# A change to a kernel

A Trainium2 kernel in Tile for eight cores. Each change is traced through the code before it is run; then its result is given, and at the end why.

## The inputs

From the reference program:

~~~python
D_MODEL = 1024
BATCH = 1
SEQ = 1024
DEPTH = 2
N_MIXERS = 2
N_ATTN_LAYERS = (DEPTH + 1) // 2
N_MLSTM_LAYERS = DEPTH // 2
ATTN_HEADS = 16
ATTN_HEAD_DIM = D_MODEL // ATTN_HEADS
DILATION_PATTERNS = ((128, 1), (512, 4), (2048, 16))
N_GROUPS = len(DILATION_PATTERNS)
ATTN_GROUP_WIDTH = ATTN_HEADS * ATTN_HEAD_DIM
ATTN_IN_WIDTH = 3 * N_GROUPS * ATTN_GROUP_WIDTH
REL_BUCKETS = 32
REL_MAX_DISTANCE = 2048
MLSTM_HEADS = 4
MLSTM_V_DIM = D_MODEL // MLSTM_HEADS
MLSTM_QK_DIM = MLSTM_V_DIM // 2
MLSTM_CHUNK = 64
CONV_WIDTH = 4
MLSTM_QK_WIDTH = 2 * MLSTM_HEADS * MLSTM_QK_DIM
MLSTM_VW = MLSTM_HEADS * MLSTM_V_DIM
MLSTM_IN_WIDTH = MLSTM_QK_WIDTH + MLSTM_VW + D_MODEL + 2 * MLSTM_HEADS
D_FF = 4 * D_MODEL
EPS = 1e-6
kernel_name = "hybrid_dilated_attn_mlstm_trunk"
_drawn_inputs = setup_float32
def setup_float32(seed: int = 0) -> dict:
    key = jax.random.key(0)
    ks = jax.random.split(key, 20)
    f32 = jnp.float32
    res_scale = (2.0 * DEPTH) ** -0.5
    nrm = lambda k, shape, sc: jax.random.normal(k, shape, f32) * sc
    f_bias = jnp.linspace(3.0, 6.0, MLSTM_HEADS, dtype=f32)
    gate_bias = jnp.concatenate([
        nrm(ks[9], (N_MLSTM_LAYERS, MLSTM_HEADS), 0.1),
        f_bias[None] + nrm(ks[10], (N_MLSTM_LAYERS, MLSTM_HEADS), 0.1)], axis=-1)
    return {
        "x": nrm(ks[0], (BATCH, SEQ, D_MODEL), 1.0),
        "mixer_norm": 1.0 + nrm(ks[1], (DEPTH, D_MODEL), 0.02),
        "mlp_norm": 1.0 + nrm(ks[2], (DEPTH, D_MODEL), 0.02),
        "rel_bias": nrm(ks[3], (REL_BUCKETS, N_GROUPS, ATTN_HEADS), 0.5),
        "attn_w_in": nrm(ks[4], (N_ATTN_LAYERS, D_MODEL, ATTN_IN_WIDTH), D_MODEL ** -0.5),
        "attn_q_gain": 1.0 + nrm(ks[5], (N_ATTN_LAYERS, N_GROUPS, ATTN_HEAD_DIM), 0.02),
        "attn_k_gain": 1.0 + nrm(ks[6], (N_ATTN_LAYERS, N_GROUPS, ATTN_HEAD_DIM), 0.02),
        "attn_w_out": nrm(ks[7], (N_ATTN_LAYERS, ATTN_GROUP_WIDTH, D_MODEL), ATTN_GROUP_WIDTH ** -0.5 * res_scale),
        "mlstm_w_in": nrm(ks[8], (N_MLSTM_LAYERS, D_MODEL, MLSTM_IN_WIDTH), D_MODEL ** -0.5),
        "mlstm_gate_bias": gate_bias,
        "mlstm_conv_w": nrm(ks[11], (N_MLSTM_LAYERS, CONV_WIDTH, MLSTM_QK_WIDTH), CONV_WIDTH ** -0.5),
        "mlstm_conv_b": nrm(ks[12], (N_MLSTM_LAYERS, MLSTM_QK_WIDTH), 0.02),
        "mlstm_out_gain": 1.0 + nrm(ks[13], (N_MLSTM_LAYERS, MLSTM_HEADS, MLSTM_V_DIM), 0.02),
        "mlstm_w_out": nrm(ks[14], (N_MLSTM_LAYERS, MLSTM_VW, D_MODEL), MLSTM_VW ** -0.5 * res_scale),
        "mlp_w_in": nrm(ks[15], (DEPTH, D_MODEL, D_FF), D_MODEL ** -0.5),
        "mlp_w_out": nrm(ks[16], (DEPTH, D_FF, D_MODEL), D_FF ** -0.5 * res_scale),
    }
def setup_float32(seed=0):
    import zlib
    import numpy as np
    out = dict(_drawn_inputs(seed))
    spreads = {}
    factors = {'mixer_norm': 7.587,
     'mlp_norm': 3.364,
     'attn_q_gain': 8.0,
     'attn_k_gain': 8.0,
     'mlstm_conv_b': 200.0,
     'mlstm_out_gain': 186.36}
    for name, (base, spread) in spreads.items():
        noise = np.random.default_rng([zlib.crc32(name.encode()), seed]).standard_normal(out[name].shape)
        drawn = base * np.exp(spread * noise) if base else spread * noise
        out[name] = __import__('jax').numpy.asarray(drawn.astype(out[name].dtype))
    for name, factor in factors.items():
        out[name] = (out[name] * factor).astype(out[name].dtype)
    return out
def setup_inputs():
    return {k: jnp.asarray(v).astype(jnp.bfloat16) for k, v in setup_float32(0).items()}
~~~

## The kernel

This version passes the check below. Parts that the changes do not touch are left out, as marked.

~~~python
import math
import numpy as np
import ml_dtypes
import concourse.bass as bass
from concourse import mybir
F16 = mybir.dt.float16
BF16 = mybir.dt.bfloat16
F32 = mybir.dt.float32
ACT = mybir.ActivationFunctionType
ALU = mybir.AluOpType
X = mybir.AxisListType.X
GROUPS = [list(range(8))]
NEG = -1.0e30
EPS = 1e-6
PATTERNS = ((128, 1), (512, 4), (2048, 16))
NRING, NLATE, GATE = 10, 3, 27
DIL = (1, 4, 8)
def input_shard_spec():
    return {"rel_bias": (None, None, ("core_a", "core_b", "hbm"))}
def _bucket(dist):
    d = np.maximum(dist.astype(np.float32), np.float32(1.0))
    large = 16 + (np.log(d / np.float32(16)) / np.float32(math.log(2048 / 16)) * np.float32(16)).astype(np.int32)
    large = np.minimum(large, 31)
    return np.where(dist < 16, dist, large)
# ... lines 25 to 44 left out
    for g, (_, dil) in enumerate(PATTERNS):
# ... lines 46 to 69 left out
class K:
    def __init__(self, tc, ins, outs):
        self.tc, self.nc, self.ins, self.out = tc, tc.nc, ins, outs[0]
    def ps(self, shape=(128, 512), dt=F32, name="ps"):
        return self.psum.tile(list(shape), dt, name=name, tag="b")
    def wchunk(self, src):
# ... lines 76 to 81 left out
        t = pool.tile([128, 4096], BF16, name="wch", tag="wch")
# ... lines 83 to 88 left out
    def spdma(self, **kw):
        return self.tc.keep_in_program_order(self.nc.sync.dma_start(**kw))
    def gate(self, src, tag):
        gd = self.nc.dram_tensor("gate_d" + tag, list(src.shape), src.dtype)
        self.spdma(out=gd[:, :], in_=src)
    def plan_ring(self):
        i = self.ins
        kp = lambda m: m.rearrange("(k p) n -> p k n", p=128)
        wo0 = i["attn_w_out"][0].rearrange("(R h i j) n -> h R i (j n)", R=8, h=2, i=16)
        wm, wo1 = i["mlstm_w_in"][0], i["mlstm_w_out"][0]
        w1 = lambda l: [kp(i["mlp_w_in"][l, :, c * 512:(c + 1) * 512]) for c in range(8)]
        w2r = [kp(i["mlp_w_out"][0, c * 512:(c + 1) * 512, :]) for c in range(8)]
        w2c = [kp(i["mlp_w_out"][1, c * 1024:(c + 1) * 1024, n * 512:(n + 1) * 512]) for n in range(2) for c in range(4)]
        self.ring = [wo0[0], wo0[1]] + w1(0) + w2r + [kp(wm[:, c * 512:(c + 1) * 512]) for c in (1, 2, 3, 0, 4, 5)] + \
                    [kp(wo1[:, c * 512:(c + 1) * 512]) for c in range(2)] + w1(1) + w2c
        self.issued, self.taken, self.gated = [], 0, True
    def issue(self, upto):
        while len(self.issued) < min(upto, len(self.ring)):
            self.issued.append(self.wchunk(self.ring[len(self.issued)]))
    def take(self, a):
        self.issue(min(self.taken + NRING + NLATE, GATE if self.gated else 99))
        t = self.issued[self.taken]
        self.taken += 1
        return t[:].rearrange("p (a b) -> p a b", a=a)
    def groups(self, W):
        return [(0, 3), (3, 3), (6, 2)] if W > 128 else [(0, 4), (4, 2), (6, 2)]
    def accs(self, W, name):
        return [self.ps((128, n, W), F32, name) for _, n in self.groups(W)]
    def residual(self, g, acc, scale, xres, xnew):
        m0, n = g
        self.nc.vector.scalar_tensor_tensor(out=xnew[:, m0:m0 + n, :], in0=acc[:], scalar=scale, in1=xres[:, m0:m0 + n, :], op0=ALU.mult, op1=ALU.add)
    def norm(self, x, W, gcol, lnb, hT, mask=None):
# ... lines 121 to 123 left out
        for i, (m0, n) in enumerate(gs):
            sq = p.tile([128, 4, W], BF16, name="nsq", tag="nsq", bufs=3)
# ... lines 126 to 128 left out
        ln = p.tile([128, W], F32, name="nln", tag="nln2", bufs=1)
        nc.scalar.activation(out=ln[:], in_=ssp[:], func=ACT.Ln, scale=1.0 / 1024, bias=self.eps[:, 0:1])
        rs = p.tile([128, W], F32, name="nrs", tag="nrs2", bufs=1)
# ... lines 132 to 136 left out
    def mlp_up(self, hT, W):
        nc, p = self.nc, self.mp
        hid = p.tile([128, 32 * 131], F16, name="hid", tag="hid", bufs=1)[:, 0:32 * W].rearrange("p (a b) -> p a b", a=32)
        for c in range(8):
# ... lines 141 to 151 left out
            for e in range(2):
                r = p.tile([128, 2, W], F16, name="mrelu", tag="mrelu", bufs=4)
# ... lines 154 to 159 left out
        gs, ac = self.groups(W), self.accs(W, "m2")
# ... lines 161 to 170 left out
    def mlp1(self, hT, xres):
        tc, nc, p = self.tc, self.nc, self.mp
        x3t = p.tile([128, 1024], F32, name="x3t", tag="go", bufs=1)
# ... lines 174 to 182 left out
        with tc.collective(replica_groups=GROUPS, shared_outs=[flat[:, 0:8192].bitcast(BF16)], sems=4) as cc:
            for n in range(2):
                ws = [self.take(8) for _ in range(4)]
                def mm(c, e):
                    for k in range(8):
                        nc.tensor.matmul(acs[2 * n + e][:], hid[:, c * 8 + k, :], ws[c][:, k, e * 256:e * 256 + 256], start=(c == 0 and k == 0), stop=(c == 3 and k == 7))
# ... lines 189 to 192 left out
                for e in range(2):
# ... lines 194 to 196 left out
                    xo = p.tile([128, 256], BF16, name="xo", tag="xo", bufs=4)
# ... lines 198 to 202 left out
    def attention(self):
        tc, nc, ins, ap = self.tc, self.nc, self.ins, self.ap
        pid = self.pid
        C = self.C
        x = ins["x"]
        qk = {}
        va = [ap.tile([128, 24, 128], F16, name=f"va{h}") for h in range(2)]
        ball = ap.tile([128, 12, 256], BF16, name="ball")
        for g in range(3):
            for w in range(2):
                for h in range(2):
                    qk[g, w, h] = ap.tile([128, 1024], F16, name=f"qk{g}{w}{h}")
        e2 = ap.tile([128, 8, 128], BF16, name="e2")
        oh = ap.tile([33, 6, 384], BF16, name="oh")
        rb = ap.tile([33, 6], BF16, name="rb")
        bp = tc.sbuf_pool(name="bp", bufs=1, reuse_waits="tile")
        bpool = bp.__enter__()
        wq = bpool.tile([128, 9, 8, 128], BF16, name="wq")
        xT = bpool.tile([128, 8, 1024], F16, name="xT")
# ... lines 222 to 224 left out
        nc.gpsimd.dma_start(out=rb[0:32, :], in_=ins["rel_bias"].rearrange("b g h -> b (g h)"))
        nc.gpsimd.dma_start(out=oh[:].rearrange("p a b -> p (a b)"), in_=C["oh"][:, :])
        self.late_consts()
        xst = [ep.tile([128, 1024], BF16, name=f"xst{i}") for i in range(8)]
        wsrc = ins["attn_w_in"][0].rearrange("(k p) (b c n) -> p b k c n", p=128, b=9, c=8)
        def loadx(i):
            nc.sync.dma_start(out=xst[i][:], in_=x[0, i * 128:(i + 1) * 128, :])
        def loadw(b):
            nc.sync.dma_start(out=wq[:, b, :, :], in_=wsrc[:, b, :, bass.ds(pid, 1), :].rearrange("p k c n -> p k (c n)"))
# ... lines 234 to 241 left out
        D = {}
        def sumsq(i):
            sa = ep.tile([128, 1], F32, name="xsa", tag="xsa", bufs=4)
            sb = ep.tile([128, 1], F32, name="xsb", tag="xsb", bufs=4)
            nc.scalar.activation(out=va[0][:, 0:4, :], in_=xst[i][:, 0:512].rearrange("p (a b) -> p a b", a=4), func=ACT.Square, accum_out=sa[:])
            nc.vector.tensor_tensor_reduce(out=va[1][:, 0:4, :].rearrange("p a b -> p (a b)"), in0=xst[i][:, 512:1024], in1=xst[i][:, 512:1024],
                                           scale=1.0 / 1024, scalar=EPS, op0=ALU.mult, op1=ALU.add, accum_out=sb[:])
            return sa, sb
        def diag(i, ss):
            ln = ep.tile([128, 1], F32, name="nln", tag="nln", bufs=4)
            rs = ep.tile([128, 1], F32, name="nrs", tag="nrs", bufs=4)
            nc.scalar.activation(out=ln[:], in_=ss[0][:], func=ACT.Ln, scale=1.0 / 1024, bias=ss[1][:, 0:1])
            nc.scalar.activation(out=rs[:], in_=ln[:], func=ACT.Exp, scale=-0.5)
            D[i] = ep.tile([128, 128], F16, name="xD", tag="xD", bufs=8)
            nc.vector.tensor_scalar(out=D[i][:], in0=self.id16[:], scalar1=rs[:, 0:1], scalar2=None, op0=ALU.mult)
        def evict(k, half, t):
            o, g = xT[:, k, half * 512:(half + 1) * 512], self.vecT[:, k:k + 1]
            if k % 2 == 0:
                nc.scalar.activation(out=o, in_=t[:], func=ACT.Copy, scale=g)
            else:
                nc.vector.tensor_scalar(out=o, in0=t[:], scalar1=g, scalar2=None, op0=ALU.mult)
        def xtrans(t, k, i):
            nc.tensor.matmul(t[:, (i % 4) * 128:(i % 4 + 1) * 128], xst[i][:, k * 128:(k + 1) * 128], D[i][:], start=True, stop=True)
        with tc.manual_schedule(engines={nc.vector.engine, nc.scalar.engine}):
            for i in range(4):
                diag(i, sumsq(i))
# ... lines 268 to 272 left out
            for k in range(7):
                xtrans(tiles[k], k, 3)
            tiles.append(self.ps(name="xtp"))
            for i in range(4):
                xtrans(tiles[7], 7, i)
            for k in range(8):
                evict(k, 0, tiles[k])
        for i in range(4, 8):
            diag(i, sumsq(i))
        for g in range(3):
            for w in range(2):
                for h in range(2):
                    t = qk[g, w, h]
                    lo, aug = (64, 64) if h == 0 else (0, 0)
                    nc.gpsimd.memset(t[lo:lo + 64, :], 0.0)
                    if w == 1:
                        nc.gpsimd.memset(t[aug:aug + 1, :], 1.0)
        nc.gpsimd.memset(va[0][:, :, 64:128], 1.0)
        nc.gpsimd.memset(va[1][:, :, 0:64], 1.0)
        def perm(apx, g):
            return apx if g == 0 else apx.rearrange("p (i r) -> p r i", r=DIL[g])
        def dst(t, rows, g, half):
            if g == 0:
                return t[rows, half * 512:(half + 1) * 512]
            return t[rows, :].rearrange("p (r h i) -> p r h i", r=DIL[g], h=2)[:, :, half, :]
        sqp = tc.sbuf_pool(name="sqp", bufs=1, reuse_waits="tile")
        e1p = sqp.__enter__()
        pend = []
        def finish():
            if not pend:
                return
            g, w, half, acc, sq = pend.pop()
            sp = self.ps(name="ssps")
            nc.tensor.matmul(sp[:], self.blk16[:], sq[:], start=True, stop=True)
            rs = e1p.tile([128, 512], F32, name="qrs", tag="qrs", bufs=2)
            nc.scalar.activation(out=rs[:], in_=sp[:], func=ACT.Ln, scale=256.0 / 64, bias=self.eps[:, 0:1])
            nc.scalar.activation(out=rs[:], in_=rs[:], func=ACT.Exp, scale=-0.5)
            for h in range(2):
                r = slice(h * 64, h * 64 + 64)
                nc.vector.scalar_tensor_tensor(
                    out=dst(qk[g, w, h], r, g, half), in0=perm(acc[r, :], g), scalar=self.qkg[r, w * 3 + g:w * 3 + g + 1],
                    in1=perm(rs[r, :], g), op0=ALU.mult, op1=ALU.mult)
        def unit(g, w, half):
            acc = self.ps(name="qkps")
            for k in range(8):
                nc.tensor.matmul(acc[:], wq[:, w * 3 + g, k, :], xT[:, k, half * 512:(half + 1) * 512], start=(k == 0), stop=(k == 7))
            sq = e1p.tile([128, 512], F16, name="sq", tag="sq", bufs=2)
            nc.scalar.activation(out=sq[:], in_=acc[:], func=ACT.Square, scale=1.0 / 16)
            finish()
            pend.append((g, w, half, acc, sq))
        def vtok(g, b, k):
            if g == 0:
                return xT[:, k, b * 128:(b + 1) * 128]
            if g == 1:
                r, n = b // 2, b % 2
                return xT[:, k, :].rearrange("p (i r) -> p r i", r=4)[:, r, n * 128:(n + 1) * 128]
            return xT[:, k, :].rearrange("p (i r) -> p r i", r=8)[:, b, :]
        def vunit(g, b4):
            acc = self.ps((128, 4, 128), F32, "vps")
            for bb in range(4):
                for k in range(8):
                    nc.tensor.matmul(acc[:, bb, :], vtok(g, b4 * 4 + bb, k), wq[:, 6 + g, k, :], start=(k == 0), stop=(k == 7))
            o = g * 8 + b4 * 4
            nc.vector.tensor_copy(out=va[0][:, o:o + 4, 0:64], in_=acc[:, :, 0:64])
            nc.scalar.copy(out=va[1][:, o:o + 4, 64:128], in_=acc[:, :, 64:128])
        m2s = {}
        def spass(g):
            m2 = ap.tile([128, 2, 8, 2], F32, name="m2", tag="m2", bufs=3)
            nc.gpsimd.memset(m2[:], NEG)
            m2s[g] = m2
            for h in range(2):
                q, kk = qk[g, 0, h], qk[g, 1, h]
                bS = ball[:, (g * 2 + h) * 2 + 1, :]
                if g < 2:
                    for u in range(4):
                        sp = self.ps((128, 4, 128), F32, "sps")
                        first = (u == 0) if g == 0 else True
                        for e in range(2):
                            b = u * 2 + e
                            qs = q[:, b * 128:(b + 1) * 128]
                            if first and e == 0:
                                o = sp[:, 1, :]
                                nc.tensor.matmul(o, self.idf[:], bS[:, 128:256], start=True, stop=False)
                                nc.tensor.matmul(o, qs, kk[:, b * 128:(b + 1) * 128], start=False, stop=True)
                            else:
                                o = sp[:, 2 * e:2 * e + 2, :].rearrange("p a b -> p (a b)")
                                nc.tensor.matmul(o, self.idf[:], bS, start=True, stop=False)
                                nc.tensor.matmul(o, qs, kk[:, (b - 1) * 128:(b + 1) * 128], start=False, stop=True)
                        s0 = 1 if first else 0
                        nc.vector.tensor_reduce(out=m2[:, h, u * 2:u * 2 + 2, :].rearrange("p a b -> p (a b)")[:, s0:4], in_=sp[:, s0:4, :], axis=X, op=ALU.max)
                else:
                    for u in range(2):
                        sp = self.ps((128, 4, 128), F32, "sps")
                        for e in range(4):
                            b = u * 4 + e
                            nc.tensor.matmul(sp[:, e, :], self.idf[:], bS[:, 128:256], start=True, stop=False)
                            nc.tensor.matmul(sp[:, e, :], q[:, b * 128:(b + 1) * 128], kk[:, b * 128:(b + 1) * 128], start=False, stop=True)
                        nc.vector.tensor_reduce(out=m2[:, h, u * 4:u * 4 + 4, 0], in_=sp[:], axis=X, op=ALU.max)
        mT = {}
        def mtrans(g):
            mx = ap.tile([128, 128], BF16, name="mx", tag="mx", bufs=3)
            nc.gpsimd.memset(mx[:], 0.0)
            m2 = m2s[g]
            nc.vector.tensor_tensor(out=mx[:, 0:16].rearrange("p (h b) -> p h b", h=2), in0=m2[:, :, :, 0], in1=m2[:, :, :, 1], op=ALU.max)
            tp = self.ps((128, 128), BF16, "mtp")
            nc.tensor.transpose(tp[:], mx[:], self.idb[:])
            mT[g] = ap.tile([128, 128], BF16, name="mt", tag="mt", bufs=3)
            nc.vector.tensor_copy(out=mT[g][:], in_=tp[:])
        def xhalf1(ks):
            for k in ks:
                t = self.ps(name="xtp1")
                for i in range(4, 8):
                    xtrans(t, k, i)
                evict(k, 1, t)
        def jmax():
            negM = e1p.tile([128, 1024], F16, name="negM")
            for half in range(2):
                bc = self.negb[half]
                a0 = e1p.tile([128, 512], F32, name="ma", tag="qrs", bufs=2)
                nc.scalar.copy(out=a0[:], in_=bc[0][:])
                a1 = e1p.tile([128, 512], F32, name="mb", tag="qrs", bufs=2)
                v4 = lambda t: t.rearrange("p (r i) -> p r i", r=4)
                w4 = lambda t: t.rearrange("p (i r) -> p r i", r=4)
                v8 = lambda t: t.rearrange("p (r i) -> p r i", r=8)
                w8 = lambda t: t.rearrange("p (i r) -> p r i", r=8)
                nc.vector.tensor_tensor(out=w4(a1[:]), in0=v4(bc[1][:]), in1=w4(a0[:]), op=ALU.min)
                nc.vector.tensor_tensor(out=w8(negM[:, half * 512:(half + 1) * 512]), in0=v8(bc[2][:]), in1=w8(a1[:]), op=ALU.min)
            for h in range(2):
                for g in (2, 1, 0):
                    row = 64 if h == 0 else 0
                    s = negM[row:row + 1, :]
                    d = qk[g, 0, h][row:row + 1, :]
                    if g > 0:
                        s = s.rearrange("p (i r) -> p r i", r=DIL[g])
                        d = d.rearrange("p (r i) -> p r i", r=DIL[g])
                    eng = (nc.gpsimd.tensor_copy, nc.scalar.copy, nc.vector.tensor_copy)[g]
                    eng(out=d, in_=s)
        unit(0, 0, 0)
        unit(0, 1, 0)
        unit(1, 0, 0)
        xhalf1((0, 1, 2))
        unit(1, 1, 0)
        xhalf1((3, 4, 5))
        unit(2, 0, 0)
        xhalf1((6, 7))
        bd = nc.dram_tensor("bias_d", [6, 6 * 384], BF16)
        tsb = ep.tile([6, 6 * 384], BF16, name="tsb")
        ohf = oh[:].rearrange("p a b -> p (a b)")
        for c in range(5):
            lo, hi = c * 512, min(c * 512 + 512, 2304)
            t = self.ps((6, 512), F32, "bps")
            nc.tensor.matmul(t[:, 0:hi - lo], rb[:], ohf[:, lo:hi], start=True, stop=True)
            (nc.scalar.copy if c % 2 else nc.vector.tensor_copy)(out=tsb[:, lo:hi], in_=t[:, 0:hi - lo])
        nc.gpsimd.dma_start(out=bd[:, :], in_=tsb[:])
        bv = ball[:].rearrange("p (g h v) c -> g v p h c", g=3, h=2)
        for g in range(3):
            for rev in range(2):
                off = (g * 2) * 2304 + (rev * 3 + g) * 384 + (128 if rev == 0 else 127)
                nc.gpsimd.dma_start(out=bv[g, rev], in_=bass.AP(bd, off - 127, [[1, 128], [2304, 2], [1, 256]]))
        nc.gpsimd.dma_start(out=e2[:].rearrange("p a b -> p (a b)"), in_=C["e2"][:, :])
        self.gate(ball[0:1, 11, 0:64], "0")
        self.issue(NRING)
        unit(2, 1, 0)
        unit(0, 0, 1)
        unit(0, 1, 1)
        unit(1, 0, 1)
        unit(1, 1, 1)
        spass(0)
        self.make_vec()
        unit(2, 0, 1)
        unit(2, 1, 1)
        mtrans(0)
        spass(1)
        finish()
        spass(2)
        vunit(0, 0)
        vunit(0, 1)
        mtrans(1)
        vunit(1, 0)
        mtrans(2)
        vunit(1, 1)
        self.negb = self.maxcast(mT, e2)
        jmax()
        vunit(2, 0)
        vunit(2, 1)
        sqp.__exit__(None, None, None)
        e0.__exit__(None, None, None)
        bp.__exit__(None, None, None)
        self.wp2cm = tc.sbuf_pool(name="wp2", bufs=NLATE, side="right", reuse_waits="tile")
        self.wp2 = self.wp2cm.__enter__()
        cp = tc.sbuf_pool(name="cp", bufs=1, reuse_waits="tile")
        cpool = cp.__enter__()
        xown = cpool.tile([128, 1024], BF16, name="xown")
        xh = cpool.tile([128, 1024], BF16, name="xh")
        nc.gpsimd.memset(xh[:], 0.0)
        self.spdma(out=xown[:], in_=x[0, bass.ds(pid * 128, 128), :])
        self.spdma(out=xh[0:3, :], in_=x[0, bass.ds((pid * 128 + 1021) % 1024, 3), :])
        self.issue(NRING + NLATE)
        yw = cpool.tile([128, 8, 131], F16, name="yw")
        yd = nc.dram_tensor("y_d", [2, 8, 64, 131], F16)
        fin0 = None
        ycm = tc.collective(replica_groups=GROUPS, shared_outs=[self.yall[0][:], self.yall[1][:]], sems=2)
        ycc = ycm.__enter__()
        def yfinish(h, pv):
            nr = slice(0, 64) if h == 0 else slice(64, 128)
            dr = slice(64, 128) if h == 0 else slice(0, 64)
            for half in range(2):
                rec = cpool.tile([128, 512], F32, name="rec", tag="rec", bufs=2)
# ... lines 481 to 494 left out
        def xwindow():
            th = self.ps((128, 8, 4), BF16, "x0h")
            for k in range(8):
                nc.tensor.matmul(th[:, k, 0:3], xh[:, k * 128:(k + 1) * 128], self.idb[:, 0:3], is_transpose=True, start=True, stop=True)
            nc.vector.tensor_copy(out=self.x0T[:, :, 0:3], in_=th[:, :, 0:3])
            t = self.ps((128, 8, 128), BF16, "x0p")
            for k in range(8):
                nc.tensor.transpose(t[:, k, :], xown[:, k * 128:(k + 1) * 128], self.idb[:])
            nc.vector.tensor_copy(out=self.x0T[:, :, 3:131], in_=t[:])
        for h in range(2):
            pv = [self.ps(name="pv") for _ in range(2)]
            started = [False, False]
            def mm(bank, o, lhsT, rhs):
                nc.tensor.matmul(o, lhsT, rhs, start=not started[bank], stop=False, skip_group_check=True)
                started[bank] = True
# ... lines 510 to 517 left out
            def pvs():
                g, un, pos, pt = queue.pop(0)
                for (kb, qb, nq), o0 in zip(un, pos):
                    vv = va[h][:, g * 8 + kb, :]
                    if g == 0:
                        for e in range(nq):
                            b = qb + e
                            mm(b // 4, pv[b // 4][:, (b % 4) * 128:(b % 4 + 1) * 128], vv, pt[:, o0 + e * 128:o0 + (e + 1) * 128])
                    elif g == 1:
                        r, n0 = qb // 2, qb % 2
                        for e in range(nq):
                            mm(n0 + e, pv[n0 + e][:].rearrange("p (i r) -> p r i", r=4)[:, r, :], vv, pt[:, o0 + e * 128:o0 + (e + 1) * 128])
                    else:
                        for half in range(2):
                            mm(half, pv[half][:].rearrange("p (i r) -> p r i", r=8)[:, qb, :], vv, pt[:, o0 + half * 64:o0 + half * 64 + 64])
            for g, un in units:
                q, kk = qk[g, 0, h], qk[g, 1, h]
                sp = self.ps(name="stps")
                off, pos = 0, []
                for (kb, qb, nq) in un:
                    n = nq * 128
                    o = sp[:, off:off + n]
                    nc.tensor.matmul(o, self.idf[:], ball[:, (g * 2 + h) * 2, 0:n], start=True, stop=False)
                    nc.tensor.matmul(o, kk[:, kb * 128:(kb + 1) * 128], q[:, qb * 128:qb * 128 + n], start=False, stop=True)
                    pos.append(off)
                    off += n
                pt = cpool.tile([128, 512], F16, name="pt", tag="pt", bufs=4)
                nc.scalar.activation(out=pt[:, 0:off], in_=sp[:, 0:off], func=ACT.Exp)
                queue.append((g, un, pos, pt))
                if h == 1 and len(queue) == 3 and fin0 is not None:
                    fin0()
                    fin0 = None
                    xwindow()
                if len(queue) > 2:
# ... lines 552 to 554 left out
            if h == 0:
                fin0 = lambda pv=pv: yfinish(0, pv)
            else:
                yfinish(1, pv)
        ycm.__exit__(None, None, None)
        cp.__exit__(None, None, None)
    def maxcast(self, mT, e2):
        nc = self.nc
        res = []
        for half in range(2):
            bc = []
            for g in range(3):
                t = self.ps(name="mbc")
                for bb in range(4):
                    if g == 0:
                        nc.tensor.matmul(t[:, bb * 128:(bb + 1) * 128], e2[:, half * 4 + bb, :], mT[g][:], start=True, stop=True)
                    elif g == 1:
                        nc.tensor.matmul(t[:, bb * 128:(bb + 1) * 128], e2[:, bb * 2 + half, :], mT[g][:], start=True, stop=True)
                    else:
                        for bx in (2 * bb, 2 * bb + 1):
                            nc.tensor.matmul(t[:, bx * 64:(bx + 1) * 64], e2[:, bx, :], mT[g][:, half * 64:(half + 1) * 64], start=True, stop=True)
                bc.append(t)
            res.append(bc)
        return res
    def make_vec0(self):
        nc = self.nc
        t = self.ps((128, 16), F32, "vecp0")
        nc.tensor.matmul(t[:], self.vec0[:], self.id16[:, 0:16], start=True, stop=True)
        nc.vector.tensor_copy(out=self.vecT[:, 0:8], in_=t[:, 0:8])
        nc.vector.tensor_scalar(out=self.qkg[:, 0:3], in0=t[:, 8:11], scalar1=0.125, scalar2=None, op0=ALU.mult)
        nc.vector.tensor_copy(out=self.qkg[:, 3:6], in_=t[:, 11:14])
    def make_vec(self):
        nc = self.nc
        t = self.ps((128, 128), F32, "vecp")
        nc.tensor.matmul(t[:], self.vec[:], self.id16[:], start=True, stop=True)
        nc.vector.tensor_copy(out=self.vecT[:, 8:80], in_=t[:, 8:80])
        self.cbh = self.pp.tile([128, 8], F32, name="cbh")
        nc.vector.tensor_scalar(out=self.cbh[:], in0=self.vecT[:, 64:72], scalar1=0.5, scalar2=None, op0=ALU.mult)
    def mlstm(self, x2, x3):
        tc, nc, ins, mp, pp = self.tc, self.nc, self.ins, self.mp, self.pp
        C = self.C
        hT = mp.tile([128, 8, 131], F16, name="hT", tag="hT", bufs=1)
        self.norm(x2, 131, 8, self.lnb[:, 0:1], hT, mask=self.cm[:, 16:19])
        qkp = mp.tile([128, 8, 131], F16, name="qkp")
        qks = mp.tile([128, 8, 128], F16, name="qks")
        def qkproj(t0):
            w = self.take(8)
            for t2 in range(2):
                acc = self.ps((128, 2, 131), F32, "qkps2")
                for e in range(2):
                    c = (t2 * 2 + e) * 128
                    for k in range(8):
                        nc.tensor.matmul(acc[:, e, :], w[:, k, c:c + 128], hT[:, k, :], start=(k == 0), stop=(k == 7))
                (nc.scalar.copy if t2 else nc.vector.tensor_copy)(out=qkp[:, t0 + t2 * 2:t0 + t2 * 2 + 2, :], in_=acc[:])
        def conv(t0):
            cps = self.ps((128, 4, 128), F32, "cps")
            for t in range(t0, t0 + 4):
                for j in range(4):
                    nc.tensor.matmul(cps[:, t - t0, :], self.cdiag[:, t, j, :], qkp[:, t, j:j + 128], start=(j == 0), stop=(j == 3))
            self.cps = cps
        def tables(name):
            tc.keep_in_program_order(nc.scalar.preload_act_table_set(name))
# ... lines 617 to 619 left out
        gt = mp.tile([128, 8], F32, name="gt")
        nc.vector.tensor_tensor(out=gt[:], in0=gp[:], in1=self.gb[:], op=ALU.add)
        li, fx = gt[:, 0:4], gt[:, 4:8]
        ab = mp.tile([128, 4], F32, name="gab")
        nc.scalar.activation(out=ab[:], in_=fx, func=ACT.Abs)
        ex = mp.tile([128, 4], F32, name="gex")
        nc.scalar.activation(out=ex[:], in_=ab[:], func=ACT.Exp, scale=-1.0)
        sp = mp.tile([128, 4], F32, name="gsp")
# ... lines 628 to 630 left out
        lf = mp.tile([128, 4], F32, name="glf")
# ... lines 632 to 635 left out
        ABs = mp.tile([128, 8], F32, name="ABs")
        a = mp.tile([128, 4], F32, name="ga")
        nc.vector.tensor_tensor(out=a[:], in0=li, in1=bps[:, 0:4], op=ALU.subtract)
        dg = mp.tile([128, 4, 128], F32, name="gdg")
        for h in range(4):
            nc.vector.tensor_scalar(out=dg[:, h, :], in0=self.id32[:], scalar1=a[:, h:h + 1], scalar2=None, op0=ALU.mult)
        b = mp.tile([128, 4], F32, name="gb8")
        nc.vector.tensor_copy(out=b[:], in_=bps[:, 0:4])
        nc.vector.tensor_copy(out=ABs[:, 4:8], in_=bps[:, 4:8])
        vaug = mp.tile([128, 4, 257], F16, name="vaug")
        nc.gpsimd.memset(vaug[:, :, 256:257], 1.0)
        def vproj(n):
            acc = self.ps((128, 2, 256), F32, "vps2")
            w = self.take(8)
            for k in range(8):
                nc.tensor.matmul(acc[:].rearrange("p a b -> p (a b)"), hT[:, k, 3:131], w[:, k, :], start=(k == 0), stop=(k == 7))
            nc.vector.tensor_copy(out=vaug[:, 2 * n, 0:256], in_=acc[:, 0, :])
            nc.scalar.copy(out=vaug[:, 2 * n + 1, 0:256], in_=acc[:, 1, :])
# ... lines 654 to 665 left out
        ws = mp.tile([128, 4], F32, name="gws")
        nc.vector.tensor_tensor(out=ws[:], in0=a[:], in1=ABs[:, 0:4], op=ALU.subtract)
        wse = mp.tile([128, 4], F32, name="gwse")
# ... lines 669 to 675 left out
        stx = mp.tile([128, 1028], F16, name="stx")
        kw = mp.tile([128, 4, 128], F16, name="kw")
# ... lines 678 to 692 left out
        abc = mp.tile([128, 4, 128], F32, name="gabc")
        nc.scalar.copy(out=abc[:], in_=abp[:])
        qkproj(0)
        gl = mp.tile([128, 4, 128], F32, name="ggl")
        for h in range(4):
            nc.vector.tensor_tensor_scan(out=gl[:, h, :], data0=abc[:, h, :], data1=abc[:, h, :], initial=NEG, op0=ALU.max, op1=ALU.max)
        glt = mp.tile([128, 4], F32, name="gglt")
        jk = dg
        nc.gpsimd.tensor_tensor(out=jk[:], in0=gl[:], in1=self.id32[:].unsqueeze(1).to_broadcast([128, 4, 128]), op=ALU.mult)
        conv(0)
        qth = mp.tile([128, 4, 128], F32, name="qth")
        for t in range(4):
            nc.scalar.activation(out=qth[:, t, :], in_=self.cps[:, t, :], func=ACT.Tanh, bias=self.cbh[:, t:t + 1], scale=0.5)
        E = mp.tile([128, 4, 128], F32, name="gE")
# ... lines 707 to 709 left out
        r1 = mp.tile([8, 9, 4], F32, name="gr1")
        r2 = mp.tile([8, 8, 4], F32, name="gr2")
# ... lines 712 to 721 left out
        go = mp.tile([128, 1024], F32, name="go", tag="go", bufs=1)
        def ogate(n):
            acc = self.ps(name="ops")
            w = self.take(8)
            for k in range(8):
                nc.tensor.matmul(acc[:], hT[:, k, 3:131], w[:, k, :], start=(k == 0), stop=(k == 7))
            nc.scalar.activation(out=go[:, n * 512:(n + 1) * 512], in_=acc[:], func=ACT.Tanh, scale=0.5)
            nc.gpsimd.tensor_scalar(out=go[:, n * 512:(n + 1) * 512], in0=go[:, n * 512:(n + 1) * 512], scalar1=1.0, scalar2=None, op0=ALU.add)
# ... lines 730 to 732 left out
        gam = mp.tile([128, 8, 4], F32, name="ggam")
        nc.vector.tensor_tensor(out=gam[:], in0=abb[:, 0:8, :], in1=cm[:, 8:16].unsqueeze(2).to_broadcast([128, 8, 4]), op=ALU.add)
        P = mp.tile([128, 4], F32, name="gP")
        nc.vector.tensor_reduce(out=P[:], in_=gam[:].rearrange("p r h -> p h r"), axis=X, op=ALU.max)
        nc.vector.tensor_scalar(out=P[:], in0=P[:], scalar1=0.0, scalar2=None, op0=ALU.max)
        wd = mp.tile([128, 8, 4], F32, name="gwd")
        nc.vector.tensor_tensor(out=wd[:], in0=gam[:], in1=P[:].unsqueeze(1).to_broadcast([128, 8, 4]), op=ALU.subtract)
        wr = mp.tile([128, 8, 4], F32, name="gwr")
        nc.scalar.activation(out=wr[:], in_=wd[:], func=ACT.Exp)
        Pp = mp.tile([128, 4], F32, name="gPp")
        nc.vector.tensor_tensor(out=Pp[:], in0=P[:], in1=abb[:, 8, :], op=ALU.add)
        nc.vector.tensor_reduce(out=glt[:], in_=jk[:], axis=X, op=ALU.add)
        G = mp.tile([128, 4], F32, name="gG")
        nc.vector.tensor_tensor(out=G[:], in0=glt[:], in1=Pp[:], op=ALU.max)
        dd = mp.tile([128, 3, 4], F32, name="gdd")
# ... lines 748 to 750 left out
        fe = mp.tile([128, 3, 4], F32, name="gfe")
# ... lines 752 to 754 left out
        W = mp.tile([128, 4, 128], F16, name="Wi")
        for h in range(4):
            nc.tensor.matmul(st[:, h, :], qks[:, 4 + h, :], qks[:, h, :], start=True, stop=True)
        qs = mp.tile([128, 32 * 131], F16, name="qsc", tag="hid", bufs=1)[:, 0:28 * 128].rearrange("p (a b) -> p a b", a=28)
# ... lines 759 to 762 left out
        f2 = mp.tile([128, 4], F32, name="gf2")
# ... lines 764 to 766 left out
        nl = mp.tile([128, 4, 257], F32, name="nl")
# ... lines 768 to 771 left out
        yt = mp.tile([128, 1024], F16, name="ym")
        yT = mp.tile([128, 8, 128], F16, name="yT2")
        nt = mp.tile([128, 4, 257], F32, name="nn")
        ss = mp.tile([128, 4], F32, name="hss")
        dn = mp.tile([128, 4], F32, name="hdn")
# ... lines 777 to 779 left out
        def heads(hb):
            hs = slice(2 * hb, 2 * hb + 2)
            for h in (2 * hb, 2 * hb + 1):
# ... lines 783 to 786 left out
                j = mp.tile([128, 256], BF16, name="hj", tag="hj", bufs=2)
# ... lines 788 to 790 left out
            rd = mp.tile([128, 2], F32, name="rd", tag="rd", bufs=2)
            nc.vector.reciprocal(out=rd[:], in_=dn[:, hs])
            v1 = mp.tile([128, 2], F32, name="v1", tag="v1", bufs=2)
# ... lines 794 to 797 left out
            rr = mp.tile([128, 2], F32, name="rr", tag="rr", bufs=2)
            nc.vector.tensor_tensor(out=rr[:], in0=rd[:], in1=v1[:], op=ALU.mult)
            rrs.append(rr)
        def scale(hb):
            rr = rrs[hb]
            for e in range(2):
                h = 2 * hb + e
                nc.vector.scalar_tensor_tensor(out=yt[:, h * 256:(h + 1) * 256], in0=nt[:, h, 0:256], scalar=rr[:, e:e + 1], in1=go[:, h * 256:(h + 1) * 256], op0=ALU.mult, op1=ALU.mult)
        def ytrans(n):
            t = self.ps((128, 4, 128), F16, "ytp")
            for k in range(4):
                nc.tensor.transpose(t[:, k, :], yt[:, (n * 4 + k) * 128:(n * 4 + k + 1) * 128], self.id16[:])
            nc.vector.tensor_tensor(out=yT[:, n * 4:n * 4 + 4, :], in0=t[:], in1=self.og[:, n * 4:n * 4 + 4].unsqueeze(2).to_broadcast([128, 4, 128]), op=ALU.mult)
        def wo1(js, m):
            for j in js:
                nc.tensor.matmul(wacc[m // 4][:, m % 4, :], wo[m // 4][:, j, m % 4 * 128:(m % 4 + 1) * 128], yT[:, j, :],
                                 start=(j == 0 and m % 4 == 0), stop=(j == 7), skip_group_check=True)
# ... lines 815 to 829 left out
    def build(self):
# ... lines 831 to 834 left out
        with tc.sbuf_pool(name="pp", bufs=1) as pp, tc.sbuf_pool(name="wp", bufs=NRING) as wp, tc.psum_pool(name="psum", bufs=8) as psum:
            self.pp, self.wp, self.psum = pp, wp, psum
            self.plan_ring()
            def const(name, shape, dt, key=None):
                t = pp.tile(shape, dt, name=name)
                nc.gpsimd.dma_start(out=t[:], in_=C[key or name][:, :])
                return t
            self.eps = pp.tile([128, 1], F32, name="eps")
            nc.vector.memset(self.eps[:], EPS)
            self.lnb = pp.tile([128, 2], F32, name="lnb")
            nc.vector.memset(self.lnb[:, 0:1], 0.0)
            nc.vector.memset(self.lnb[:, 1:2], math.log(0.125))
            self.id16 = pp.tile([128, 128], F16, name="id16")
            nc.scalar.dma_start(out=self.id16[:], in_=C["id16"][:, :])
            self.vec0 = pp.tile([128, 128], BF16, name="vec0")
# ... lines 850 to 854 left out
            self.vec = pp.tile([128, 128], BF16, name="vec")
            nc.vector.memset(self.vec[:], 0.0)
            self.vecT = pp.tile([128, 86], F32, name="vecT")
            self.qkg = pp.tile([128, 6], F32, name="qkg")
            def vload(r, src):
                nc.gpsimd.dma_start(out=self.vec[r:r + src.shape[0], 0:src.shape[1]], in_=src)
            def late_consts():
                self.blk16 = const("blk16", [128, 128], F16)
                vload(8, rows(ins["mixer_norm"][1:2, :]))
                vload(16, rows(ins["mlp_norm"][:, :]))
                vload(32, rows(ins["mlstm_conv_w"][0]))
                vload(64, rows(ins["mlstm_conv_b"][:, :]))
                vload(72, rows(ins["mlstm_out_gain"].rearrange("a h v -> a (h v)")))
                self.idb = const("idb", [128, 128], BF16)
                self.idf = const("idf", [128, 128], BF16)
                self.oneb = const("oneb", [128, 128], BF16)
                self.wg = pp.tile([128, 8, 8], BF16, name="wg")
                nc.gpsimd.dma_start(out=self.wg[:], in_=ins["mlstm_w_in"][0, :, 3072:3080].rearrange("(k p) n -> p k n", p=128))
            self.late_consts = late_consts
            self.x0T = pp.tile([128, 8, 131], BF16, name="x0T")
            self.yall = [pp.tile([128, 4 * 131], F16, name=f"yall{h}") for h in range(2)]
# ... lines 876 to 878 left out
            with tc.sbuf_pool(name="mp", bufs=1, reuse_waits="tile") as mp:
# ... lines 880 to 884 left out
                self.cm = mp.tile([128, 20], F32, name="cm")
                nc.sync.dma_start(out=self.cm[:], in_=C["cm"][bass.ds(pid, 1), :, :].rearrange("a b c -> (a b) c"))
                self.dl = mp.tile([8, 16], F32, name="dl")
                nc.gpsimd.dma_start(out=self.dl[:], in_=C["dl"][:, :])
                self.lm = mp.tile([8, 1], F32, name="lm")
                nc.gpsimd.dma_start(out=self.lm[:], in_=C["lm"][bass.ds(pid, 1), :, :].rearrange("a b c -> (a b) c"))
                self.gb = mp.tile([128, 8], BF16, name="gbias")
                nc.gpsimd.dma_start(out=self.gb[:], in_=ins["mlstm_gate_bias"][0:1, :].to_broadcast([128, 8]))
                self.og = mp.tile([128, 8], F32, name="og")
                nc.gpsimd.tensor_scalar(out=self.og[:], in0=self.vecT[:, 72:80], scalar1=0.5, scalar2=None, op0=ALU.mult)
                self.cdiag = mp.tile([128, 8, 4, 128], BF16, name="cdiag")
# ... lines 896 to 898 left out
                x1 = mp.tile([128, 8, 131], F32, name="x1")
                x2 = mp.tile([128, 8, 131], F32, name="x2")
                self.ABr = mp.tile([8, 8], F32, name="ABr")
                self.sall = mp.tile([128, 8, 1028], F16, name="sall")
# ... lines 903 to 915 left out
                hT = mp.tile([128, 8, 131], F16, name="hT", tag="hT", bufs=1)
# ... lines 917 to 923 left out
                hT = mp.tile([128, 8, 128], F16, name="hTf", tag="hTf", bufs=1)
# ... lines 925 to 927 left out
    def mconst(self, name, dt):
        t = self.mp.tile([128, 128], dt, name=name)
        self.nc.gpsimd.dma_start(out=t[:], in_=self.C[name][:, :])
        return t
    def dbg(self, name, t):
        if not DBG:
            return
        W = t.shape[2]
        d = self.nc.dram_tensor(name, [128, 8, W], F32)
        self.nc.gpsimd.dma_start(out=d[:, :, :], in_=t[:])
DBG = True
def kernel(tc, ins, outs):
    K(tc, ins, outs).build()
~~~

## The check

Each version is built for the chip and then run in the instruction-level simulator with its race detector on. The run must end, and the outputs must be finite and agree with the reference within bounds. A version can fail by a data race, a semaphore race, a deadlock, NaN or inf, wrong values, a read of memory that it has not written, or a refusal by the build. The simulator fills memory that was never written with NaN and refuses most reads of bytes that still belong to an earlier tile. Tile gives a tile its slot at its first write; tiles of one tag take their slots in the order in which the code first writes them, while other ready work may be reordered; a deadlock over slots is found when the kernel is built. The race detector takes semaphore waits and drains, with what follows from them, as order. Queue order serves between TensorE's matmuls and transposes, except in the row-tile case below; on another engine it does not order a compute instruction's write after an earlier compute instruction's read, whatever the distance. It also counts as data races, when nothing orders them, two engines on one PSUM bank and 32-partition quadrant, reads included; two matmuls from different row tiles of one tiling mode into one bank and quadrant; and two Pool instructions in which different Q7 cores both read or both write the same 16 partitions, the cores being counted from each operand's start partition. A wait on an engine's compute instruction covers its earlier compute instructions. Most reads of SBUF or PSUM bytes last written under another tensor's name are refused, padding included.

## Change 1, to the kernel above

~~~diff
--- before.py
+++ after.py
@@ -222,9 +222,9 @@
         e0 = tc.sbuf_pool(name="e0", bufs=1, reuse_waits="tile")
         ep = e0.__enter__()
         nc.vector.memset(rb[:], 1.0)
+        self.late_consts()
         nc.gpsimd.dma_start(out=rb[0:32, :], in_=ins["rel_bias"].rearrange("b g h -> b (g h)"))
         nc.gpsimd.dma_start(out=oh[:].rearrange("p a b -> p (a b)"), in_=C["oh"][:, :])
-        self.late_consts()
         xst = [ep.tile([128, 1024], BF16, name=f"xst{i}") for i in range(8)]
         wsrc = ins["attn_w_in"][0].rearrange("(k p) (b c n) -> p b k c n", p=128, b=9, c=8)
         def loadx(i):
@@ -263,8 +263,12 @@
         def xtrans(t, k, i):
             nc.tensor.matmul(t[:, (i % 4) * 128:(i % 4 + 1) * 128], xst[i][:, k * 128:(k + 1) * 128], D[i][:], start=True, stop=True)
         with tc.manual_schedule(engines={nc.vector.engine, nc.scalar.engine}):
-            for i in range(4):
-                diag(i, sumsq(i))
+            ss = {}
+            for i in range(5):
+                if i < 4:
+                    ss[i] = sumsq(i)
+                if i:
+                    diag(i - 1, ss[i - 1])
             tiles = [self.ps(name="xtp") for _ in range(7)]
             for i in range(3):
                 for k in range(7):
@@ -277,8 +281,6 @@
                 xtrans(tiles[7], 7, i)
             for k in range(8):
                 evict(k, 0, tiles[k])
-        for i in range(4, 8):
-            diag(i, sumsq(i))
         for g in range(3):
             for w in range(2):
                 for h in range(2):
@@ -327,53 +329,44 @@
                 r, n = b // 2, b % 2
                 return xT[:, k, :].rearrange("p (i r) -> p r i", r=4)[:, r, n * 128:(n + 1) * 128]
             return xT[:, k, :].rearrange("p (i r) -> p r i", r=8)[:, b, :]
-        def vunit(g, b4):
+        def vgen(g, b4):
             acc = self.ps((128, 4, 128), F32, "vps")
             for bb in range(4):
                 for k in range(8):
                     nc.tensor.matmul(acc[:, bb, :], vtok(g, b4 * 4 + bb, k), wq[:, 6 + g, k, :], start=(k == 0), stop=(k == 7))
+                if bb < 3:
+                    yield
             o = g * 8 + b4 * 4
-            nc.vector.tensor_copy(out=va[0][:, o:o + 4, 0:64], in_=acc[:, :, 0:64])
+            nc.scalar.copy(out=va[0][:, o:o + 4, 0:64], in_=acc[:, :, 0:64])
             nc.scalar.copy(out=va[1][:, o:o + 4, 64:128], in_=acc[:, :, 64:128])
+            yield
         m2s = {}
-        def spass(g):
-            m2 = ap.tile([128, 2, 8, 2], F32, name="m2", tag="m2", bufs=3)
-            nc.gpsimd.memset(m2[:], NEG)
-            m2s[g] = m2
+        def sgen(g):
+            m2 = m2s[g] = ap.tile([128, 16], F32, name="m2", tag="m2", bufs=3)
+            per = 4 if g == 2 else 2
             for h in range(2):
                 q, kk = qk[g, 0, h], qk[g, 1, h]
                 bS = ball[:, (g * 2 + h) * 2 + 1, :]
-                if g < 2:
-                    for u in range(4):
-                        sp = self.ps((128, 4, 128), F32, "sps")
-                        first = (u == 0) if g == 0 else True
-                        for e in range(2):
-                            b = u * 2 + e
-                            qs = q[:, b * 128:(b + 1) * 128]
-                            if first and e == 0:
-                                o = sp[:, 1, :]
-                                nc.tensor.matmul(o, self.idf[:], bS[:, 128:256], start=True, stop=False)
-                                nc.tensor.matmul(o, qs, kk[:, b * 128:(b + 1) * 128], start=False, stop=True)
-                            else:
-                                o = sp[:, 2 * e:2 * e + 2, :].rearrange("p a b -> p (a b)")
-                                nc.tensor.matmul(o, self.idf[:], bS, start=True, stop=False)
-                                nc.tensor.matmul(o, qs, kk[:, (b - 1) * 128:(b + 1) * 128], start=False, stop=True)
-                        s0 = 1 if first else 0
-                        nc.vector.tensor_reduce(out=m2[:, h, u * 2:u * 2 + 2, :].rearrange("p a b -> p (a b)")[:, s0:4], in_=sp[:, s0:4, :], axis=X, op=ALU.max)
-                else:
-                    for u in range(2):
-                        sp = self.ps((128, 4, 128), F32, "sps")
-                        for e in range(4):
-                            b = u * 4 + e
-                            nc.tensor.matmul(sp[:, e, :], self.idf[:], bS[:, 128:256], start=True, stop=False)
-                            nc.tensor.matmul(sp[:, e, :], q[:, b * 128:(b + 1) * 128], kk[:, b * 128:(b + 1) * 128], start=False, stop=True)
-                        nc.vector.tensor_reduce(out=m2[:, h, u * 4:u * 4 + 4, 0], in_=sp[:], axis=X, op=ALU.max)
+                for u in range(8 // per):
+                    sp = self.ps((128, 512), F32, "sps")
+                    todo = []
+                    for e in range(per):
+                        b = u * per + e
+                        n = 1 if g == 2 or (b == 0 if g == 0 else b % 2 == 0) else 2
+                        o = sp[:, e * (512 // per):e * (512 // per) + n * 128]
+                        nc.tensor.matmul(o, q[:, b * 128:(b + 1) * 128], kk[:, (b + 1 - n) * 128:(b + 1) * 128], start=True, stop=True)
+                        todo.append((o, n, b))
+                    for o, n, b in todo:
+                        jk = e1p.tile([128, 256], BF16, name="sjk", tag="sjk", bufs=2)
+                        nc.vector.tensor_tensor_reduce(out=jk[:, 0:n * 128], in0=o, in1=bS[:, 256 - n * 128:256], scale=1.0, scalar=NEG,
+                                                       op0=ALU.add, op1=ALU.max, accum_out=m2[:, h * 8 + b:h * 8 + b + 1])
+                    yield
         mT = {}
         def mtrans(g):
             mx = ap.tile([128, 128], BF16, name="mx", tag="mx", bufs=3)
             nc.gpsimd.memset(mx[:], 0.0)
             m2 = m2s[g]
-            nc.vector.tensor_tensor(out=mx[:, 0:16].rearrange("p (h b) -> p h b", h=2), in0=m2[:, :, :, 0], in1=m2[:, :, :, 1], op=ALU.max)
+            nc.vector.tensor_copy(out=mx[:, 0:16], in_=m2[:])
             tp = self.ps((128, 128), BF16, "mtp")
             nc.tensor.transpose(tp[:], mx[:], self.idb[:])
             mT[g] = ap.tile([128, 128], BF16, name="mt", tag="mt", bufs=3)
@@ -408,7 +401,11 @@
                     eng = (nc.gpsimd.tensor_copy, nc.scalar.copy, nc.vector.tensor_copy)[g]
                     eng(out=d, in_=s)
         unit(0, 0, 0)
+        for i in (4, 5):
+            diag(i, sumsq(i))
         unit(0, 1, 0)
+        for i in (6, 7):
+            diag(i, sumsq(i))
         unit(1, 0, 0)
         xhalf1((0, 1, 2))
         unit(1, 1, 0)
@@ -436,25 +433,44 @@
         unit(0, 0, 1)
         unit(0, 1, 1)
         unit(1, 0, 1)
+        for c in range(6):
+            t = self.ps(name="flip")
+            bb = ball[:, 2 * c:2 * c + 2, :].rearrange("p a b -> p (a b)")
+            nc.tensor.matmul(t[:], self.idf[:], bb, start=True, stop=True)
+            nc.scalar.copy(out=bb, in_=t[:])
+        def adv(it, n):
+            for _ in range(n):
+                next(it, None)
+        vq = (x for a in ((1, 0), (1, 1), (2, 0), (2, 1)) for x in vgen(*a))
+        s0, s1, s2 = sgen(0), sgen(1), sgen(2)
+        adv(s0, 2)
         unit(1, 1, 1)
-        spass(0)
+        adv(s0, 2)
+        adv(vq, 1)
+        unit(2, 0, 1)
+        adv(s0, 2)
+        adv(vq, 1)
+        unit(2, 1, 1)
+        adv(s0, 3)
+        adv(vq, 1)
         self.make_vec()
-        unit(2, 0, 1)
-        unit(2, 1, 1)
+        finish()
         mtrans(0)
-        spass(1)
-        finish()
-        spass(2)
-        vunit(0, 0)
-        vunit(0, 1)
+        for _ in range(8):
+            adv(s1, 1)
+            adv(vq, 1)
+        adv(s1, 1)
         mtrans(1)
-        vunit(1, 0)
+        for _ in range(5):
+            adv(s2, 1)
+            adv(vq, 1)
         mtrans(2)
-        vunit(1, 1)
+        adv(vq, 9)
         self.negb = self.maxcast(mT, e2)
         jmax()
-        vunit(2, 0)
-        vunit(2, 1)
+        for b4 in range(2):
+            for _ in vgen(0, b4):
+                pass
         sqp.__exit__(None, None, None)
         e0.__exit__(None, None, None)
         bp.__exit__(None, None, None)
@@ -534,15 +550,26 @@
                 q, kk = qk[g, 0, h], qk[g, 1, h]
                 sp = self.ps(name="stps")
                 off, pos = 0, []
+                bias = ball[:, (g * 2 + h) * 2, :]
                 for (kb, qb, nq) in un:
                     n = nq * 128
                     o = sp[:, off:off + n]
-                    nc.tensor.matmul(o, self.idf[:], ball[:, (g * 2 + h) * 2, 0:n], start=True, stop=False)
-                    nc.tensor.matmul(o, kk[:, kb * 128:(kb + 1) * 128], q[:, qb * 128:qb * 128 + n], start=False, stop=True)
+                    if g == 2:
+                        nc.tensor.matmul(o, self.idb[:], bias[:, 0:n], start=True, stop=False)
+                    nc.tensor.matmul(o, kk[:, kb * 128:(kb + 1) * 128], q[:, qb * 128:qb * 128 + n], start=g < 2, stop=True)
                     pos.append(off)
                     off += n
+                src = sp
+                if g < 2:
+                    src = cpool.tile([128, 512], F32, name="sT", tag="sT", bufs=3)
+                    if off == 512:
+                        v = lambda t: t[:].rearrange("p (a b) -> p a b", a=2)
+                        nc.vector.tensor_tensor(out=v(src), in0=v(sp), in1=bias.unsqueeze(1).to_broadcast([128, 2, 256]), op=ALU.add)
+                    else:
+                        for o0, (_, _, nq) in zip(pos, un):
+                            nc.vector.tensor_tensor(out=src[:, o0:o0 + nq * 128], in0=sp[:, o0:o0 + nq * 128], in1=bias[:, 0:nq * 128], op=ALU.add)
                 pt = cpool.tile([128, 512], F16, name="pt", tag="pt", bufs=4)
-                nc.scalar.activation(out=pt[:, 0:off], in_=sp[:, 0:off], func=ACT.Exp)
+                nc.scalar.activation(out=pt[:, 0:off], in_=src[:, 0:off], func=ACT.Exp)
                 queue.append((g, un, pos, pt))
                 if h == 1 and len(queue) == 3 and fin0 is not None:
                     fin0()
~~~

### Trace

1. The diff, hunk by hunk.
- `late_consts()` moves ahead of the `rb` and `oh` DMAs on the Pool queue.
- `diag`/`sumsq` for i 0 to 3 are skewed by one trip (tags xsa, xsb, nln, nrs, xD).
- `diag(i, sumsq(i))` for 4 to 7 leaves its place before the `qk`/`va` memsets, and returns after `unit(0, 0, 0)` and `unit(0, 1, 0)`.
- `vunit` becomes `vgen`; the `va[0]` eviction goes to ScalarE.
- `spass` becomes `sgen`: m2 is [128, 16], the bias is added by `tensor_tensor_reduce`, new tag sjk.
- `mtrans` copies m2 into mx.
- `ball` is flipped in place through six PSUM tiles, and the order of units is rewritten.
- The score loop adds bias on VectorE through new tag sT; g == 2 uses `idb`.

2. `late_consts` earlier: it fills blk16, rows of `vec`, idb, idf, oneb and wg. `vec` is memset in `build` before `attention`. `rb[0:32]` still follows `memset(rb[:], 1.0)`. No reader moves ahead of its writer.

3. Skewed loop: trip 0 runs sumsq(0); trip 1 runs sumsq(1), diag(0); trip 4 runs diag(3) only. Two sa/sb pairs are live against bufs=4, and D has eight slots for eight names. Fine.

4. `sumsq(4..7)` after the memsets. Are its outputs harmless there? It writes scratch to `out=va[0][:, 0:4, :]` (Square) and to `out=va[1][:, 0:4, :]...` (products with scale=1.0/1024). Those cover all 128 columns of blocks 0 to 3. The memsets `nc.gpsimd.memset(va[0][:, :, 64:128], 1.0)` and `va[1][:, :, 0:64]` stay where they were, before `perm`. Formerly every sumsq preceded them; now four follow. Tile keeps write-after-write in code order, so after sumsq(7) `va[0][p, a, 64+c]` holds a square of `xst[7]`, and `va[1][p, a, 0:64]` a square, scaled by 1/1024 if the scale reaches `out`.

5. Does anything restore the ones? `vgen(0, 0)` has o = 0 and writes `va[0][:, 0:4, 0:64]` and `va[1][:, 0:4, 64:128]`: the other halves. No printed line writes the ones again. `pvs` uses `vv = va[h][:, g * 8 + kb, :]`; for g = 0 and kb 0 to 3 this takes the damaged blocks. `yfinish` names `dr` rows 64:128 for h = 0 and 0:64 for h = 1, exactly the ones columns, as denominator rows. So for keys 0 to 511 of group 0 each weight enters the denominator multiplied by a square of x instead of 1. This is certain on every schedule.

6. Finite or not? The gains of q and k are about 8 each, so after normalisation and the 0.125 the scores have a spread near 8·8·√64/8 = 64. The softmax is close to one-hot, and `pt` is F16, so distant weights vanish. Where a group-0 key below 512 wins, the denominator is about x² (h = 0) or x²/1024 (h = 1). The value is about 7.6, from mixer_norm's factor 7.587. For h = 1 the quotient exceeds F16's 65504 once x² < 0.12, that is |x| < 0.34, roughly a quarter of entries. Even unscaled, |x| < 0.011 overflows, about 1 % of entries over some hundred winning tokens times 64 columns. Some scaled squares round to zero in F16 as well. The outputs `yw`, `y_d` and `yall` are all F16, so inf is to be expected. The body of `yfinish` is partly left out; only the division by `dr` rows is inferred, from `rec`.

7. `sgen`: g = 0, b = 0 has n = 1, `o = sp[:, 0:128]`, bias `bS[:, 128:256]`; b = 1 has n = 2, `sp[:, 256:512]`, keys 0 to 255. g = 1 has n = 1 on even b. g = 2 steps 128 columns. Columns h*8+b cover all 16 of m2, so no memset is needed, and mx keeps the (h b) order. One PSUM and one SBUF input are legal on VectorE. Each bank's matmuls and reductions are on one tile, so Tile serialises them.

8. Trips: s0 has eight yields and gets 2+2+2+3; s1 gets nine for eight; s2 five for four; vq sixteen from 1+1+1+8+5, before `adv(vq, 9)`. The first s0 step needs unit (0,1,1) finished, which happens inside `unit(1, 0, 1)`. `finish()` runs before s1, and s2 follows. Could the held `vps` tile deadlock eight slots? About twelve tiles start between its first and last matmul. Slots come from a free pool, and the passing `pv` tiles are likewise held across about ten `stps` tiles, so only live tiles count, and those stay below eight. During the flips one pending acc plus six tiles make seven.

9. Flip: the DMA rows ascend as off−127+p+c, so `idf` must reverse partitions (its contents are left out). After the copy `ball` holds the result formerly obtained in PSUM; bf16 through fp32 returns unchanged. All twelve slots are flipped, and `idb` for g == 2 agrees. The gate DMA reads `ball` before the overwrite, a dependency Tile tracks.

10. Score bias: `start=g < 2` opens the group correctly. When off == 512, two 256-column pieces are assumed; the list of units is left out. Otherwise the pieces are written singly and cover 0:off. sT costs 6 KiB after bp, e0 and sqp, over 60 KiB, have closed.

11. Space at the attention peak: wp 81920, pp about 6600, ap about 51400, bp 34816, e0 about 23550, sqp 9216 including 1024 for sjk: about 207500 of about 212,800. The left-out lines prevent an exact total, and the growth is 1 KiB.

12. Weighing: no ordering or build fault appears on the printed lines. The certain fault is the lost ones in blocks 0 to 3 of both va tiles. It ruins denominators for keys 0 to 511; given near one-hot weights and F16 outputs, inf is forecast to appear, with finite wrong values as the alternative.

Verdict before the run: it produces NaN or inf (chance of passing: 3 in 100).

### Result

The version produced NaN or inf.

~~~text
concourse.bass_interp.WorkerFailure: Worker process crashed during simulation: 1 (exit code 1), 2 (exit code 1), 3 (exit code 1), 4 (exit code 1), 5 (exit code 1), 6 (exit code 1), 7 (exit code 1), 8 (exit code 1)
Worker 1 raised bass_rust.NonfiniteError: dt.float32@pv_1184_set+32768:[[512, 64], [1, 512]]_acted has 3 nonfinite elements, 0.0091552734375%
(The other workers' errors are in this exception's `raised`, and on stderr.)
~~~

## Trying a fix

Steps 4 and 5 hold the fault. In worker 1's message, offset 32768 of `pv_1184_set` is 64·512: rows 64:128, the h = 0 denominator rows. Of 64·512 elements 3 are nonfinite, 0.00916 %. The ones must be written after `sumsq(7)`, which keeps the delayed loads.

~~~diff
--- before.py
+++ after.py
@@ -290,6 +290,4 @@
                     if w == 1:
                         nc.gpsimd.memset(t[aug:aug + 1, :], 1.0)
-        nc.gpsimd.memset(va[0][:, :, 64:128], 1.0)
-        nc.gpsimd.memset(va[1][:, :, 0:64], 1.0)
         def perm(apx, g):
             return apx if g == 0 else apx.rearrange("p (i r) -> p r i", r=DIL[g])
@@ -407,4 +405,6 @@
         for i in (6, 7):
             diag(i, sumsq(i))
+        nc.gpsimd.memset(va[0][:, :, 64:128], 1.0)
+        nc.gpsimd.memset(va[1][:, :, 0:64], 1.0)
         unit(1, 0, 0)
         xhalf1((0, 1, 2))
~~~

Every `sumsq` now comes before both memsets, and `vgen` writes only the other halves, so all denominator columns hold 1.0 when `pvs` reads them. No tile or byte is added. The Pool queue now waits for `sumsq(7)` before the bias DMAs, but nothing that `sumsq` needs comes later on that queue. The remaining risk is a value error in the flip or the new bias additions that the nonfinite stop hid; their printed indices agree, so a pass is likely. Chance of passing: 88 in 100.

The patched version passed the check.

The pass confirms that the ones must follow the last scratch write, and that no other fault stops this check; the patched version was not run on a chip. The patch cures the fault and keeps the later `sumsq` calls. It gives up the early memsets, which now wait for `sumsq(7)`. The try's "keeps the delayed loads" is false: the change delays the `diag(i, sumsq(i))` calls, and `loadx` is not moved. The try's "the h = 0 denominator rows" is an inference: rows 64:128 are the value rows for h = 1, and the message does not print the head. The lines of `yfinish` that apply the activation are left out. The hunks were not tested singly.

## Why change 1 failed

Tile keeps two writes of the same bytes in the order in which the code makes them, so the last writer in the code decides what `pvs` reads. Before the change every `sumsq` stood above the two memsets, and that place alone protected the ones in blocks 0 to 3.

On a chip the same ordered writes leave the same wrong denominators, so the harm is real and not only an objection of the checker.

The trace in hindsight. Steps 4 and 5 decided it, and they hold.

Step 6 forecast the right kind of failure but is partly false in its route. "so inf is to be expected" rested on F16 outputs; the message names a dt.float32 view of `pv` after an activation, so the run stopped before those outputs decided anything. Whether they overflow too is not shown. How the wrong ones became 3 nonfinite elements is not printed either; squares that round to zero in F16 would give zero denominators, which fits but is inferred. The estimates of a quarter and 1 % rest on a guess about which keys win and on the left-out body of `yfinish`.

The passing run settles the doubts of steps 8 to 11 for the simulator: units, slots, flip, bias and space are the same in the patched version. Two sentences there are still false, without effect on the verdict. In step 8 the first s0 step does not need unit (0,1,1): it reads columns 0 to 255 of `q` and `kk`, which the half-0 units wrote. In step 11 the growth is 832 bytes per partition, not 1 KiB, since the three m2 slots shrink from 128 to 64 bytes each.

To carry over. When a change moves work that borrows a tile as scratch, list every constant set in that tile. For the columns that the scratch writes cover, check that the constant's write still follows the last scratch write and comes before the constant's first read.
